# A change to a kernel

A Trainium2 kernel in Tile for eight cores. Each change is traced through the code before it is run; then its result is given, and at the end why.

## The reference

~~~python
import jax, jax.numpy as jnp
from jax import lax
import numpy as np
D_MODEL = 1024
BATCH = 1
SEQ = 512
DEPTH = 1
PLE_DIM = 256
CONV_WIDTH = 1024
CONV_K = 3
N_HEADS = 4
QK_DIM = 1024
V_DIM = 2048
DK = QK_DIM // N_HEADS
DV = V_DIM // N_HEADS
CHUNK = 64
EPS = 1e-6
SPLIT_SIZES = (CONV_WIDTH, CONV_WIDTH, CONV_WIDTH, CONV_WIDTH,
               QK_DIM, QK_DIM, V_DIM, V_DIM, V_DIM, N_HEADS, N_HEADS,
               D_MODEL, D_MODEL)
N_IN = sum(SPLIT_SIZES)
SPLIT_POINTS = tuple(int(s) for s in np.cumsum(SPLIT_SIZES)[:-1])
kernel_name = "hybrid_shortconv_mlstm_gated_merge"
def rmsnorm(x, g):
    xf = x.astype(jnp.float32)
    y = xf * lax.rsqrt(jnp.mean(xf * xf, axis=-1, keepdims=True) + EPS)
    return (y * g.astype(jnp.float32)).astype(x.dtype)
def causal_short_conv(u, w, b):
    s = u.shape[1]
    up = jnp.pad(u, ((0, 0), (CONV_K - 1, 0), (0, 0)))
    y = up[:, 0:s] * w[0]
    for j in range(1, CONV_K):
        y = y + up[:, j:j + s] * w[j]
    return y + b
def mlstm_chunkwise(q, k, v, i_raw, f_raw):
    bsz, s = q.shape[0], q.shape[1]
    nc = s // CHUNK
    f32 = jnp.float32
    def to_chunks(t):
        return t.astype(f32).reshape(bsz, nc, CHUNK, N_HEADS, -1).transpose(1, 0, 3, 2, 4)
    def gate_chunks(t):
        return t.astype(f32).reshape(bsz, nc, CHUNK, N_HEADS).transpose(1, 0, 3, 2)
    qc = to_chunks(q) * (DK ** -0.5)
    kc = to_chunks(k)
    vc = to_chunks(v)
    lic = gate_chunks(i_raw)
    lfc = jax.nn.log_sigmoid(gate_chunks(f_raw))
    mask = jnp.tril(jnp.ones((CHUNK, CHUNK), dtype=bool))
    def step(carry, xs):
        c_st, n_st, m_st = carry
        qq, kk, vv, li, lf = xs
        bcum = jnp.cumsum(lf, axis=-1)
        dmat = bcum[..., :, None] - bcum[..., None, :] + li[..., None, :]
        dmat = jnp.where(mask, dmat, -jnp.inf)
        a = bcum + m_st[..., None]
        m_row = jnp.maximum(a, jnp.max(dmat, axis=-1))
        sc = jnp.einsum('bhld,bhsd->bhls', qq, kk) * jnp.exp(dmat - m_row[..., None])
        inter = jnp.exp(a - m_row)
        num = (jnp.einsum('bhls,bhsv->bhlv', sc, vv)
               + inter[..., None] * jnp.einsum('bhld,bhdv->bhlv', qq, c_st))
        den = jnp.sum(sc, axis=-1) + inter * jnp.einsum('bhld,bhd->bhl', qq, n_st)
        h = num / jnp.maximum(jnp.abs(den), jnp.exp(-m_row))[..., None]
        b_last = bcum[..., -1]
        g = b_last[..., None] - bcum + li
        m_new = jnp.maximum(b_last + m_st, jnp.max(g, axis=-1))
        w = jnp.exp(g - m_new[..., None])
        decay = jnp.exp(b_last + m_st - m_new)
        c_new = decay[..., None, None] * c_st + jnp.einsum('bhsd,bhsv->bhdv', kk * w[..., None], vv)
        n_new = decay[..., None] * n_st + jnp.einsum('bhs,bhsd->bhd', w, kk)
        return (c_new, n_new, m_new), h
    init = (jnp.zeros((bsz, N_HEADS, DK, DV), f32),
            jnp.zeros((bsz, N_HEADS, DK), f32),
            jnp.full((bsz, N_HEADS), -jnp.inf, f32))
    _, hs = lax.scan(step, init, (qc, kc, vc, lic, lfc))
    return hs.transpose(1, 0, 3, 2, 4).reshape(bsz, s, N_HEADS, DV)
def setup_float32(seed: int = 0) -> dict:
    key = jax.random.key(0)
    ks = jax.random.split(key, 16)
    nrm = jax.random.normal
    f32 = jnp.float32
    x = nrm(ks[0], (BATCH, SEQ, D_MODEL), f32)
    p = nrm(ks[1], (DEPTH, BATCH, SEQ, PLE_DIM), f32)
    g_mix = 1.0 + 0.02 * nrm(ks[2], (DEPTH, D_MODEL), f32)
    w_in = nrm(ks[3], (DEPTH, D_MODEL, N_IN), f32) * D_MODEL ** -0.5
    conv_w = nrm(ks[4], (DEPTH, CONV_K, CONV_WIDTH), f32) * CONV_K ** -0.5
    conv_b = 0.02 * nrm(ks[5], (DEPTH, CONV_WIDTH), f32)
    w_a_out = nrm(ks[6], (DEPTH, CONV_WIDTH, D_MODEL), f32) * CONV_WIDTH ** -0.5
    gb_noise = 0.1 * nrm(ks[7], (DEPTH, 2 * N_HEADS), f32)
    f_offset = jnp.concatenate([jnp.zeros((N_HEADS,), f32), jnp.linspace(3.0, 6.0, N_HEADS, dtype=f32)])
    b_gates = gb_noise + f_offset
    g_head = 1.0 + 0.02 * nrm(ks[8], (DEPTH, V_DIM), f32)
    w_b_out = nrm(ks[9], (DEPTH, V_DIM, D_MODEL), f32) * V_DIM ** -0.5
    w_o = nrm(ks[10], (DEPTH, D_MODEL, D_MODEL), f32) * D_MODEL ** -0.5
    g_ple = 1.0 + 0.02 * nrm(ks[11], (DEPTH, D_MODEL), f32)
    w_ple_gate = nrm(ks[12], (DEPTH, D_MODEL, D_MODEL), f32) * D_MODEL ** -0.5
    w_ple = nrm(ks[13], (DEPTH, PLE_DIM, D_MODEL), f32) * PLE_DIM ** -0.5
    g_final = 1.0 + 0.02 * nrm(ks[14], (D_MODEL,), f32)
    return {"x": x, "p": p, "g_mix": g_mix, "w_in": w_in, "conv_w": conv_w,
            "conv_b": conv_b, "w_a_out": w_a_out, "b_gates": b_gates,
            "g_head": g_head, "w_b_out": w_b_out, "w_o": w_o, "g_ple": g_ple,
            "w_ple_gate": w_ple_gate, "w_ple": w_ple, "g_final": g_final}
def reference_float32(x, p, g_mix, w_in, conv_w, conv_b, w_a_out, b_gates, g_head,
              w_b_out, w_o, g_ple, w_ple_gate, w_ple, g_final):
    bsz, s = x.shape[0], x.shape[1]
    for l in range(DEPTH):
        hn = rmsnorm(x, g_mix[l])
        proj = jnp.einsum('bsd,de->bse', hn, w_in[l])
        (xa, ba, ca, za, q, k, v, o, zb, ig, fg, ga, gb) = jnp.split(proj, SPLIT_POINTS, axis=-1)
        ya = ba * causal_short_conv(ca * xa, conv_w[l], conv_b[l])
        ya = jnp.einsum('bsc,cd->bsd', ya * jax.nn.silu(za), w_a_out[l])
        ig = ig + b_gates[l, :N_HEADS]
        fg = fg + b_gates[l, N_HEADS:]
        hb = mlstm_chunkwise(q.reshape(bsz, s, N_HEADS, DK), k.reshape(bsz, s, N_HEADS, DK),
                             v.reshape(bsz, s, N_HEADS, DV), ig, fg)
        hb = rmsnorm(hb, g_head[l].reshape(N_HEADS, DV)).reshape(bsz, s, V_DIM).astype(x.dtype)
        yb = jax.nn.sigmoid(o) * hb * jax.nn.silu(zb)
        yb = jnp.einsum('bsv,vd->bsd', yb, w_b_out[l])
        merged = jax.nn.sigmoid(ga) * ya + jax.nn.sigmoid(gb) * yb
        x = x + jnp.einsum('bsd,de->bse', merged, w_o[l])
        gate = jax.nn.sigmoid(jnp.einsum('bsd,de->bse', rmsnorm(x, g_ple[l]), w_ple_gate[l]))
        x = x + gate * jnp.einsum('bsp,pd->bsd', p[l], w_ple[l])
    return rmsnorm(x, g_final)
_drawn_inputs = setup_float32
def setup_float32(seed=0):
    import zlib
    import numpy as np
    out = dict(_drawn_inputs(seed))
    spreads = {}
    factors = {'g_mix': 4.185,
     'conv_b': 44.696,
     'g_head': 64.0,
     'g_ple': 64.0,
     'g_final': 8.251,
     'p': 8.0,
     'w_ple_gate': 8.0,
     'w_ple': 8.0}
    for name, (base, spread) in spreads.items():
        noise = np.random.default_rng([zlib.crc32(name.encode()), seed]).standard_normal(out[name].shape)
        drawn = base * np.exp(spread * noise) if base else spread * noise
        out[name] = __import__('jax').numpy.asarray(drawn.astype(out[name].dtype))
    for name, factor in factors.items():
        out[name] = (out[name] * factor).astype(out[name].dtype)
    return out
def setup_inputs():
    return {k: jnp.asarray(v).astype(jnp.bfloat16) for k, v in setup_float32(0).items()}
def reference(**inputs):
    out = reference_float32(**{k: v.astype(jnp.float32) for k, v in inputs.items()})
    return jax.tree.map(lambda v: v.astype(jnp.bfloat16), out)
~~~

## The kernel

This version passes the check below.

~~~python
import math
from contextlib import ExitStack
import concourse.bass as bass
from concourse import mybir
from concourse.libnrt import PhysicalAddress, get_dma_mask_from_physical, logical_to_physical_core_id
F32 = mybir.dt.float32
F16 = mybir.dt.float16
BF16 = mybir.dt.bfloat16
ACT = mybir.ActivationFunctionType
OP = mybir.AluOpType
AX = mybir.AxisListType
ALL = ("core_a", "core_b", "hbm")
PAIRS = ("core_a", "core_b")
S, D, KB, TB, TL = 512, 1024, 8, 4, 64
EPS = 1e-6
NF = 12
NWARM = 11
OFF = dict(xa=0, ba=1024, ca=2048, za=3072, q=4096, k=5120, v=6144, o=8192, zb=10240,
           gates=12288, ga=12296, gb=13320)
def peer(arm, r):
    phys = logical_to_physical_core_id(arm.logical - arm.logical % 8 + r, arm.node_id_4, trn_type="TRN2")
    return PhysicalAddress.from_phys(phys), get_dma_mask_from_physical(int(arm) % 128, phys)
def send(cc, sem, arm, r, dst, src):
    pa, mask = peer(arm, r)
    cc.remote_dma(dst, src, remote_sem=sem, pid=pa.pnc, routing_id=pa.rid, dma_engine_mask=mask)
def input_shard_spec():
    return {
        "p": (None, None, ALL, None),
        "conv_w": (None, None, PAIRS),
        "conv_b": (None, PAIRS),
        "g_head": (None, ALL),
    }
def kernel(tc, ins, outs):
    nc = tc.nc
    pe, dve, act, pool, sp = nc.tensor, nc.vector, nc.scalar, nc.gpsimd, nc.sync
    ET = mybir.EngineType
    out = outs[0]
    win = ins["w_in"][0].rearrange("(k p) n -> p k n", p=128)
    ALLC = [list(range(8))]
    def after(later, earlier):
        tc.add_manual_dep(later.ins, earlier.ins.name,
                          mybir.DependencyInfo(mybir.DependencyClass.Sync, mybir.DependencyReason.DATA),
                          reason="load order")
    with ExitStack() as st:
        cp = st.enter_context(tc.sbuf_pool(name="const", bufs=1))
        wp = st.enter_context(tc.sbuf_pool(name="wts", bufs=1))
        bp = st.enter_context(tc.sbuf_pool(name="big", bufs=1))
        kp = st.enter_context(tc.sbuf_pool(name="work", bufs=2))
        pp = st.enter_context(tc.psum_pool(name="psum", bufs=8))
        st.enter_context(tc.manual_schedule(engines={ET.PE, ET.SP, ET.DVE, ET.Activation}))
        w1 = ExitStack()
        w1p = w1.enter_context(tc.sbuf_pool(name="w1", bufs=1))
        def psum(shape=(128, 512), dt=F32):
            return pp.tile(list(shape), dt, name="ps", tag="ps")
        def ft(nm, shape=(128, S)):
            return kp.tile(list(shape), F32, name=nm, tag="f", bufs=NF)
        u_snd = bp.tile([128, 8, 2, TL], BF16, name="u_snd")
        u_rcv = bp.tile([128, 8, 2, TL], BF16, name="u_rcv")
        ya_snd = bp.tile([128, 8, TL], BF16, name="ya_snd")
        ya_rcv = bp.tile([128, 8, TL], BF16, name="ya_rcv")
        sg_snd = bp.tile([128, 8, 2, TL], BF16, name="sg_snd")
        sg_rcv = bp.tile([128, 8, 2, TL], BF16, name="sg_rcv")
        st_snd = bp.tile([128, TB], F32, name="st_snd")
        st_rcv = bp.tile([128, 8, TB], F32, name="st_rcv")
        o_snd = bp.tile([TL, D], BF16, name="o_snd")
        yx = bp.tile([128, 2, S], BF16, name="yx")
        yx_rcv = bp.tile([128, S], BF16, name="yx_rcv")
        qk = bp.tile([128, 2, 2, S], F16, name="qk")
        cst = ExitStack()
        cc = cst.enter_context(tc.collective(replica_groups=ALLC, sems=6,
                                            shared_outs=[qk[:], yx_rcv[:], u_rcv[:], ya_rcv[:], sg_rcv[:], st_rcv[:]]))
        xt = w1p.tile([128, TB, D], BF16, name="xt")
        gmx = cp.tile([8, 128], BF16, name="gmx")
        for tb in range(TB):
            sp.dma_start(out=xt[:, tb, :], in_=ins["x"][0, tb * 128:(tb + 1) * 128, :])
            if tb == 0:
                sp.dma_start(out=gmx[:], in_=ins["g_mix"][0].rearrange("(a b) -> a b", b=128))
        act.preload_act_table_set("natural_log_exp_and_others")
        def index(eng):
            pid = eng.partition_id()
            return pid, (pid >> 1).with_bounds(min_val=0, max_val=3), (pid & 1).with_bounds(min_val=0, max_val=1)
        pid, hd, par = index(sp)
        _, _, par_act = index(act)
        loads = []
        def chain(ins_, depth):
            if len(loads) >= depth:
                after(ins_, loads[-depth])
            loads.append(ins_)
        wv = w1p.tile([128, KB, 264], BF16, name="wv")
        sp.dma_start(out=wv[:, :, 0:256], in_=win[:, :, bass.ds(OFF["v"] + pid * 256, 256)])
        sp.dma_start(out=wv[:, :, 256:264], in_=win[:, :, OFF["gates"]:OFF["gates"] + 8])
        bgb = cp.tile([128, 8], BF16, name="bgb")
        sp.dma_start(out=bgb[:], in_=ins["b_gates"][0:1, :].to_broadcast([128, 8]))
        def load_w(nm, off, n):
            w = w1p.tile([128, KB, n], BF16, name="w_" + nm)
            chain(sp.dma_start(out=w[:], in_=win[:, :, bass.ds(off, n)]), 4)
            return w
        wqk = load_w("qk", OFF["q"] + par * 1024 + hd * 256, 256)
        wo_ = load_w("o", OFF["o"] + pid * 256, 256)
        wzb = load_w("zb", OFF["zb"] + pid * 256, 256)
        vecs = cp.tile([128, 128], BF16, name="vecs")
        dve.memset(vecs[:], 0.0)
        sp.dma_start(out=vecs[0:8, :], in_=ins["g_ple"][0].rearrange("(a b) -> a b", b=128))
        sp.dma_start(out=vecs[8:14, :], in_=ins["conv_w"][0].rearrange("c (b p) -> (c b) p", p=128))
        sp.dma_start(out=vecs[14:16, :], in_=ins["conv_b"][0].rearrange("(b p) -> b p", p=128))
        sp.dma_start(out=vecs[16:18, :], in_=ins["g_head"][0].rearrange("(a b) -> a b", b=128))
        sp.dma_start(out=vecs[18:26, :], in_=ins["g_final"][:].rearrange("(a b) -> a b", b=128))
        GPLE, CW, GH, GF = 0, 8, 16, 18
        wc1 = load_w("c1", par * OFF["za"] + hd * 256, 256)
        wc2 = load_w("c2", ((pid + 1) & 1) * 1024 + (hd * 256 + 1024), 256)
        wgg = load_w("gg", OFF["ga"] + par * 1024 + hd * 256, 256)
        pown = cp.tile([TL, 256], BF16, name="pown")
        sp.dma_start(out=pown[:], in_=ins["p"][0, 0])
        wple = wp.tile([128, 2, D], BF16, name="wple")
        chain(sp.dma_start(out=wple[:], in_=ins["w_ple"][0].rearrange("(k p) n -> p k n", p=128)), 3)
        def load_full(nm, src, kb):
            w = wp.tile([128, kb, D], BF16, name="f_" + nm)
            v = src.rearrange("(k p) n -> p k n", p=128)
            for i in range(kb):
                chain(sp.dma_start(out=w[:, i, :], in_=v[:, i, :]), 4)
            return w
        wb = load_full("wb", ins["w_b_out"][0], 16)
        wa = load_full("wa", ins["w_a_out"][0], 8)
        wo = load_full("wo", ins["w_o"][0], 8)
        wg = load_full("wg", ins["w_ple_gate"][0], 8)
        warm = cp.tile([128, 512], BF16, name="warm")
        dve.memset(warm[:], 0.0)
        nhalf = cp.tile([128, 4], F32, name="nhalf")
        dve.memset(nhalf[:], -0.5)
        def ident(dt, nm):
            t = cp.tile([128, 128], dt, name=nm)
            dve.memset(t[:], 0.0)
            pool.affine_select(out=t[:], in_=t[:], compare_op=OP.not_equal, fill=1.0, base=0,
                               pattern=[[-1, 128]], channel_multiplier=1)
            return t
        idb = ident(BF16, "idb")
        id16 = ident(F16, "id16")
        id32 = ident(F32, "id32")
        mask = cp.tile([128, 128], F32, name="mask")
        dve.memset(mask[:], 0.0)
        pool.affine_select(out=mask[:], in_=mask[:], compare_op=OP.is_ge, fill=-1e30, base=0,
                           pattern=[[1, 128]], channel_multiplier=-1)
        tri = cp.tile([128, 128], F32, name="tri")
        dve.memset(tri[:], 1.0)
        pool.affine_select(out=tri[:], in_=tri[:], compare_op=OP.is_ge, fill=0.0, base=0,
                           pattern=[[1, 128]], channel_multiplier=-1)
        ones32 = cp.tile([128, 512], F32, name="ones32")
        dve.memset(ones32[:], 1.0)
        onesb = cp.tile([128, 128], BF16, name="onesb")
        dve.memset(onesb[:], 1.0)
        epsc = cp.tile([128, 1], F32, name="epsc")
        dve.memset(epsc[:], EPS)
        ups = [kp.tile([128, S + 2], F32, name="ups%d" % b, bufs=1) for b in range(2)]
        for b in range(2):
            dve.memset(ups[b][:, 0:2], 0.0)
        ctab = cp.tile([128, 2, 9], F32, name="ctab")
        dve.memset(ctab[:], 0.0)
        dve.memset(ctab[:, 1, 4:6], 0.5)
        dve.memset(ctab[:, 1, 8:9], 0.5)
        _, hd_dve, par_dve = index(dve)
        wps = psum()
        def warmup(n):
            for i in range(n):
                pe.matmul(wps[:], lhsT=warm[:, 0:128], rhs=warm[:], start=True, stop=True)
        warmup(8)
        gmp = psum((128, 8), BF16)
        pe.transpose(gmp[:], gmx[:], idb[0:8, 0:8])
        gmT = cp.tile([128, 8], F32, name="gmT")
        ss = kp.tile([128, TB], F32, name="ss", bufs=1)
        rr = kp.tile([128, TB], F32, name="rr", bufs=1)
        hT = bp.tile([128, KB, S], F16, name="hT")
        vsb = bp.tile([128, TB, 256], F16, name="vsb")
        gr = kp.tile([128, TB, 8], F32, name="gr", bufs=1)
        dgs = {}
        def sumsq(tb):
            junk = kp.tile([128, D], BF16, name="junk", tag="f", bufs=NF)
            act.activation(junk[:], xt[:, tb, :], ACT.Square, accum_out=ss[:, tb:tb + 1])
        def norm_r(tb):
            dve.tensor_scalar(rr[:, tb:tb + 1], ss[:, tb:tb + 1], 1.0 / D, EPS, op0=OP.mult, op1=OP.add)
            pool.tensor_tensor(rr[:, tb:tb + 1], rr[:, tb:tb + 1], nhalf[:, 0:1], op=OP.pow)
        def norm_d(tb):
            dgs[tb] = kp.tile([128, 128], F16, name="dg", bufs=4)
            dve.tensor_scalar(dgs[tb][:], id16[:], rr[:, tb:tb + 1], None, op0=OP.mult)
        def tr(tb, h):
            ps = psum((128, 4, 128))
            for k in range(4):
                kb = h * 4 + k
                pe.matmul(ps[:, k, :], lhsT=xt[:, tb, kb * 128:(kb + 1) * 128], rhs=dgs[tb][:],
                          start=True, stop=True)
            return ps
        def evac(tb, h, ps, eng):
            if eng is dve:
                dve.tensor_tensor(hT[:, h * 4:h * 4 + 4, tb * 128:(tb + 1) * 128], ps[:],
                                  gmT[:, h * 4:h * 4 + 4].unsqueeze(2).to_broadcast([128, 4, 128]), op=OP.mult)
            else:
                for k in range(4):
                    act.activation(hT[:, h * 4 + k, tb * 128:(tb + 1) * 128], ps[:, k, :], ACT.Copy,
                                   scale=gmT[:, h * 4 + k:h * 4 + k + 1])
        def vproj(tb):
            ps = psum((128, 264))
            for kb in range(KB):
                pe.matmul(ps[:], lhsT=hT[:, kb, tb * 128:(tb + 1) * 128], rhs=wv[:, kb, :],
                          start=kb == 0, stop=kb == KB - 1)
            return ps
        def vevac(tb, ps):
            dve.tensor_tensor(gr[:, tb, :], ps[:, 256:264], bgb[:], op=OP.add)
            act.copy(vsb[:, tb, :], ps[:, 0:256])
        for tb in range(TB):
            sumsq(tb)
        norm_r(0)
        dve.tensor_copy(gmT[:], gmp[:])
        norm_d(0)
        t00, t01 = tr(0, 0), tr(0, 1)
        for i in range(6):
            pe.matmul(wps[:, 0:256], lhsT=warm[:, 0:128], rhs=warm[:, 0:256], start=True, stop=True)
        norm_r(1)
        evac(0, 0, t00, dve)
        norm_d(1)
        t10, t11 = tr(1, 0), tr(1, 1)
        norm_r(2)
        evac(0, 1, t01, dve)
        evac(1, 1, t11, act)
        norm_d(2)
        v0 = vproj(0)
        t20, t21 = tr(2, 0), tr(2, 1)
        norm_r(3)
        evac(1, 0, t10, dve)
        norm_d(3)
        v1 = vproj(1)
        t30, t31 = tr(3, 0), tr(3, 1)
        evac(2, 0, t20, dve)
        evac(2, 1, t21, act)
        evac(3, 0, t30, dve)
        v2 = vproj(2)
        evac(3, 1, t31, dve)
        v3 = vproj(3)
        vevac(0, v0)
        vevac(1, v1)
        vevac(2, v2)
        vevac(3, v3)
        def proj(w, j=0, at=None, also=None):
            ps = psum()
            for kb in range(KB):
                if kb == at:
                    also()
                pe.matmul(ps[:], lhsT=w[:, kb, j * 128:(j + 1) * 128], rhs=hT[:, kb, :],
                          start=kb == 0, stop=kb == KB - 1)
            return ps
        il = kp.tile([128, 2, TB], F32, name="il", bufs=1)
        fr = kp.tile([128, TB], F32, name="fr", bufs=1)
        dve.tensor_copy(fr[:], gr[:, :, bass.ds(hd_dve + 4, 1)].squeeze(2))
        dve.tensor_copy(il[:, 0, :], gr[:, :, bass.ds(hd_dve, 1)].squeeze(2))
        fa = kp.tile([128, TB], F32, name="fa", bufs=1)
        act.activation(fa[:], fr[:], ACT.Abs)
        act.activation(fa[:], fa[:], ACT.Exp, scale=-1.0)
        act.activation(fa[:], fa[:], ACT.Ln, bias=1.0)
        dve.scalar_tensor_tensor(out=il[:, 1, :], in0=fr[:], scalar=0.0, in1=fa[:],
                                 op0=OP.min, op1=OP.subtract)
        lfb = kp.tile([128, TB], F32, name="lfb", bufs=1)
        dve.memset(lfb[:, 0:1], 0.0)
        dve.tensor_tensor_scan(lfb[:, 1:], ones32[:, 0:TB - 1], il[:, 1, 0:TB - 1], 0.0, op0=OP.mult, op1=OP.add)
        def gate_cols():
            pe.matmul(fps[:], lhsT=tri[:], rhs=il[:, 1, :], start=True, stop=False)
            pe.matmul(fps[:], lhsT=ones32[:, 0:128], rhs=lfb[:], start=False, stop=True)
        fps = psum((128, TB))
        def qkproj(j, **kw):
            act.copy(qk[:, bass.ds(par_act, 1), j, :].squeeze(1), proj(wqk, j, **kw)[:])
        qkproj(0, at=6, also=gate_cols)
        Fcol = kp.tile([128, TB], F32, name="Fcol", bufs=1)
        dve.tensor_copy(Fcol[:], fps[:])
        g = kp.tile([128, TB], F32, name="g", bufs=1)
        dve.tensor_tensor(g[:], il[:, 0, :], Fcol[:], op=OP.subtract)
        gc = kp.tile([128, TB], F32, name="gc", bufs=1)
        dve.tensor_scalar(gc[:], g[:], -math.log(16.0), None, op0=OP.add)
        gps = psum()
        def gate_rows():
            for tb in range(TB):
                pe.matmul(gps[:, tb * 128:(tb + 1) * 128], lhsT=g[:, tb:tb + 1].to_broadcast([128, 128]),
                          rhs=id32[:], start=True, stop=True)
        qkproj(1, at=1, also=gate_rows)
        M = ft("M")
        dve.tensor_tensor_scan(M[:], ones32[:], gps[:], -3.0e38, op0=OP.mult, op1=OP.max)
        nM = ft("nM", (128, TB, 128))
        dve.tensor_tensor(nM[:], mask[:].unsqueeze(1).to_broadcast([128, TB, 128]),
                          M[:].rearrange("p (a b) -> p a b", b=128), op=OP.subtract)
        for arm in tc.SwitchCoreId([ET.Pool], n=128):
            me = arm.logical % 8
            send(cc, cc.sems[4], arm, me ^ 1, qk[:, me & 1], qk[:, me & 1])
            cc.wait_inc(cc.sems[4], bin(peer(arm, me ^ 1)[1]).count("1"), acquire=[qk[:]])
        qT, kT = qk[:, 0], qk[:, 1]
        xown = bp.tile([128, D], BF16, name="xown")
        dve.tensor_copy(xown[:], xt[:, bass.ds(hd_dve, 1), :].squeeze(1))
        xsel = cp.tile([128, TL], BF16, name="xsel")
        dve.tensor_copy(xsel[:], idb[:, bass.ds(par_dve * TL, TL)])
        W = []
        for j in range(TB):
            w = ft("W%d" % j, (128, S - 128 * j))
            act.activation(w[:, 0:128], nM[:, j, :], ACT.Exp, bias=gc[:, j:j + 1])
            if j < TB - 1:
                act.activation(w[:, 128:], M[:, (j + 1) * 128:], ACT.Exp, bias=gc[:, j:j + 1], scale=-1.0)
            W.append(w)
        Mcol = kp.tile([128, TB], F32, name="Mcol", bufs=1)
        for j in range(TB):
            jk = kp.tile([128, 128], F32, name="jk")
            dve.scalar_tensor_tensor(out=jk[:], in0=M[:, j * 128:(j + 1) * 128], scalar=1.0, in1=id32[:],
                                     op0=OP.mult, op1=OP.mult, accum_out=Mcol[:, j:j + 1])
        dve.tensor_tensor(Mcol[:], Mcol[:], Fcol[:], op=OP.add)
        em = kp.tile([128, TB], F32, name="em", bufs=1)
        act.activation(em[:], Mcol[:], ACT.Exp, scale=-1.0)
        vps = psum((128, 128), BF16)
        pe.transpose(vps[:], vecs[:], idb[:])
        vec = cp.tile([128, 26], F32, name="vec")
        dve.tensor_copy(vec[:], vps[:, 0:26])
        dve.tensor_copy(ctab[:, 0, 0:8], vec[:, CW:CW + 8])
        csel = cp.tile([128, 9], F32, name="csel")
        dve.tensor_copy(csel[:], ctab[:, bass.ds(par_dve, 1), :].squeeze(1))
        gh4 = cp.tile([128, 2], F32, name="gh4")
        dve.tensor_scalar(gh4[:], vec[:, GH:GH + 2], 0.25, None, op0=OP.mult)
        to, tz, Bn = [None] * 2, [None] * 2, [None] * 2
        def gate_o(b):
            ps = proj(wo_, b)
            to[b] = ft("to")
            act.activation(to[b][:], ps[:], ACT.Tanh, scale=0.5)
        def gate_z(b, ps):
            tz[b] = ft("tz")
            act.activation(tz[b][:], ps[:], ACT.Tanh, scale=0.5)
        def gate_m(b, ps):
            dve.scalar_tensor_tensor(out=to[b][:], in0=to[b][:], scalar=1.0, in1=ps[:], op0=OP.add, op1=OP.mult)
            dve.scalar_tensor_tensor(out=tz[b][:], in0=tz[b][:], scalar=1.0, in1=to[b][:], op0=OP.add, op1=OP.mult)
        def gate_n(b):
            Bn[b] = ft("Bn")
            dve.scalar_tensor_tensor(out=Bn[b][:], in0=nps[b][:], scalar=gh4[:, b:b + 1], in1=tz[b][:],
                                     op0=OP.mult, op1=OP.mult)
        gate_o(0)
        pz = proj(wzb, 0)
        gate_z(0, pz)
        P = []
        for j in range(TB):
            n = S - 128 * j
            sps = psum((128, n))
            for d in range(2):
                pe.matmul(sps[:], lhsT=kT[:, d, j * 128:(j + 1) * 128], rhs=qT[:, d, j * 128:],
                          start=d == 0, stop=d == 1)
            pj = kp.tile([128, n], BF16, name="P%d" % j, bufs=1)
            dve.tensor_tensor(pj[:], sps[:], W[j][:], op=OP.mult)
            P.append(pj)
        gate_m(0, pz)
        gate_o(1)
        nps = [psum(), psum()]
        sqs = []
        for b in range(2):
            for j in range(TB):
                pe.matmul(nps[b][:, j * 128:], lhsT=vsb[:, j, b * 128:(b + 1) * 128], rhs=P[j][:],
                          start=j == 0, stop=j == TB - 1)
            sq = kp.tile([128, S], BF16, name="sq")
            act.activation(sq[:], nps[b][:], ACT.Square, scale=512.0 ** -0.5)
            sqs.append(sq)
        dps = psum((128, 2, TB))
        for tb in range(TB):
            for j in range(tb + 1):
                pe.matmul(dps[:, 0, tb:tb + 1], lhsT=P[j][:, (tb - j) * 128:(tb - j + 1) * 128], rhs=onesb[:, 0:1],
                          start=j == 0, stop=j == tb)
        da = kp.tile([128, TB], F32, name="da", bufs=1)
        act.activation(da[:], dps[:, 0, :], ACT.Abs)
        dve.tensor_tensor(da[:], da[:], em[:], op=OP.max)
        dm2 = kp.tile([128, TB], F32, name="dm2", bufs=1)
        dve.scalar_tensor_tensor(out=dm2[:], in0=da[:], scalar=0.5 * EPS, in1=da[:], op0=OP.mult, op1=OP.mult)
        gate_n(0)
        qps = psum((128, TB))
        def ssq():
            for tb in range(TB):
                for b in range(2):
                    pe.matmul(qps[:, tb:tb + 1], lhsT=sqs[b][:, tb * 128:(tb + 1) * 128], rhs=onesb[:, 0:1],
                              start=b == 0, stop=b == 1)
        pz = proj(wzb, 1, at=6, also=ssq)
        dve.tensor_tensor(st_snd[:], qps[:], dm2[:], op=OP.add)
        inc = cc.remote_dma_broadcast_einops(st_rcv[:], st_snd[:], remote_sem=cc.sems[0], repeat="R p c -> S p R c")
        cc.wait_inc(cc.sems[0], inc, acquire=[st_rcv[:]])
        gate_z(1, pz)
        gate_m(1, pz)
        gate_n(1)
        yc = [None] * 2
        def conv_a(b, ps):
            t = ft("ct")
            act.activation(t[:], ps[:], ACT.Tanh, scale=csel[:, 8:9])
            dve.scalar_tensor_tensor(out=t[:], in0=t[:], scalar=1.0, in1=ps[:], op0=OP.add, op1=OP.mult)
            return t
        def conv_u(b, t, ps):
            dve.tensor_tensor(ups[b][:, 2:], ps[:], t[:], op=OP.mult)
            yc[b] = ft("yc")
            act.activation(yc[b][:], ups[b][:, 0:S], ACT.Identity, scale=csel[:, b:b + 1], bias=csel[:, 6 + b:7 + b])
        def conv_y(b):
            dve.scalar_tensor_tensor(out=yc[b][:], in0=ups[b][:, 1:1 + S], scalar=csel[:, 2 + b:3 + b],
                                     in1=yc[b][:], op0=OP.mult, op1=OP.add)
            dve.scalar_tensor_tensor(out=yx[:, b, :], in0=ups[b][:, 2:2 + S], scalar=csel[:, 4 + b:5 + b],
                                     in1=yc[b][:], op0=OP.mult, op1=OP.add)
        ct = conv_a(0, proj(wc1, 0))
        ps = proj(wc2, 0)
        rh = kp.tile([128, TB], F32, name="rh", bufs=1)
        h2 = (hd_dve * 2).with_bounds(min_val=0, max_val=6)
        h3 = (hd_dve * 2 + 1).with_bounds(min_val=1, max_val=7)
        dve.tensor_tensor(rh[:], st_rcv[:, bass.ds(h2, 1), :].squeeze(1), st_rcv[:, bass.ds(h3, 1), :].squeeze(1),
                          op=OP.add)
        pool.tensor_tensor(rh[:], rh[:], nhalf[:], op=OP.pow)
        conv_u(0, ct, ps)
        d32 = [kp.tile([128, 128], F32, name="d32", bufs=4) for _ in range(TB)]
        for tb in range(TB):
            (dve if tb < 2 else pool).tensor_scalar(d32[tb][:], id32[:], rh[:, tb:tb + 1], None, op0=OP.mult)
        ps = proj(wc1, 1)
        conv_y(0)
        ct = conv_a(1, ps)
        rps = psum()
        for tb in range(TB):
            pe.matmul(rps[:, tb * 128:(tb + 1) * 128], lhsT=ones32[:, 0:128], rhs=d32[tb][:], start=True, stop=True)
        rhb = ft("rhb")
        act.copy(rhb[:], rps[:])
        for b in range(2):
            dve.tensor_tensor(u_snd[:, :, b, :], Bn[b][:].rearrange("p (s t) -> p s t", t=TL),
                              rhb[:].rearrange("p (s t) -> p s t", t=TL), op=OP.mult)
        inc = cc.remote_dma_broadcast_einops(u_rcv[:], u_snd[:], remote_sem=cc.sems[1],
                                             rearrange="R p S b t -> S p R b t")
        cc.wait_inc(cc.sems[1], inc, acquire=[u_rcv[:]])
        conv_u(1, ct, proj(wc2, 1))
        conv_y(1)
        for arm in tc.SwitchCoreId([ET.Pool], n=128):
            me = arm.logical % 8
            send(cc, cc.sems[5], arm, me ^ 1, yx_rcv[:], yx[:, (me & 1) ^ 1])
            cc.wait_inc(cc.sems[5], bin(peer(arm, me ^ 1)[1]).count("1"), acquire=[yx_rcv[:]])
        ptp = psum((128, 2, TL), BF16)
        for j in range(2):
            pe.transpose(ptp[:, j, :], pown[:, j * 128:(j + 1) * 128], idb[0:TL, 0:TL])
        pT = kp.tile([128, 2, TL], BF16, name="pT", bufs=1)
        dve.tensor_copy(pT[:], ptp[:])
        for j in range(2):
            ps = proj(wgg, j)
            tg = ft("tg")
            act.activation(tg[:], ps[:], ACT.Tanh, scale=0.5)
            dve.tensor_scalar(sg_snd[:, :, j, :], tg[:].rearrange("p (s t) -> p s t", t=TL), 0.5, 0.5,
                              op0=OP.mult, op1=OP.add)
        inc = cc.remote_dma_broadcast_einops(sg_rcv[:], sg_snd[:], remote_sem=cc.sems[3],
                                             rearrange="R p S j t -> S p R j t")
        cc.wait_inc(cc.sems[3], inc, acquire=[sg_rcv[:]])
        dve.tensor_tensor(ya_snd[:].rearrange("p s t -> p (s t)"), yx[:, bass.ds(par_dve, 1), :].squeeze(1),
                          yx_rcv[:], op=OP.mult)
        inc = cc.remote_dma_broadcast_einops(ya_rcv[:], ya_snd[:], remote_sem=cc.sems[2],
                                             rearrange="R p S t -> S p R t")
        cc.wait_inc(cc.sems[2], inc, acquire=[ya_rcv[:]])
        sgv = sg_rcv[:].rearrange("p (h g) j t -> p g h j t", g=2)
        dgf = cp.tile([128, KB, 128], BF16, name="dgf")
        for m in range(KB):
            dve.tensor_scalar(dgf[:, m, :], idb[:], vec[:, GF + m:GF + m + 1], None, op0=OP.mult)
        cst.close()
        w1.close()
        op_ = st.enter_context(tc.sbuf_pool(name="o", bufs=1, reuse_waits="tile"))
        o_rcv = op_.tile([TL, 8, D], BF16, name="o_rcv")
        c2 = st.enter_context(tc.collective(replica_groups=ALLC, sems=1, shared_outs=[o_rcv[:]]))
        H = 4
        def halves():
            return [psum((128, H, TL)) for _ in range(2)]
        x1p = halves()
        for m in range(KB):
            pe.matmul(x1p[m // H][:, m % H, :], lhsT=xown[:, m * 128:(m + 1) * 128], rhs=xsel[:],
                      start=m % H == 0, stop=False, skip_group_check=True)
        plp = psum((128, KB, TL))
        for m in range(KB):
            for j in range(2):
                pe.matmul(plp[:, m, :], lhsT=wple[:, j, m * 128:(m + 1) * 128], rhs=pT[:, j, :],
                          start=j == 0, stop=j == 1)
        plh = ft("plh", (128, KB, TL))
        act.activation(plh[:], plp[:], ACT.Copy, scale=0.5)
        act.preload_act_table_set("natural_log_exp_and_others")
        ybp = halves()
        for m in range(KB):
            for r in range(8):
                for b in range(2):
                    pe.matmul(ybp[m // H][:, m % H, :], lhsT=wb[:, r * 2 + b, m * 128:(m + 1) * 128],
                              rhs=u_rcv[:, r, b, :], start=r == 0 and b == 0, stop=r == 7 and b == 1)
        yap = halves()
        def mul_g(nm, src, gate, h):
            t = ft(nm, (128, H, TL))
            dve.tensor_tensor(t[:].rearrange("p (a j) t -> p a j t", j=2),
                              src[h][:].rearrange("p (a j) t -> p a j t", j=2),
                              sgv[:, gate, 2 * h:2 * h + 2], op=OP.mult)
            return t
        mg = [kp.tile([128, H, TL], BF16, name="mg%d" % h, bufs=1) for h in range(2)]
        m2 = [mul_g("m2%d" % h, ybp, 1, h) for h in range(2)]
        for m in range(KB):
            h = m // H
            for r in range(8):
                pe.matmul(yap[h][:, m % H, :], lhsT=wa[:, r, m * 128:(m + 1) * 128], rhs=ya_rcv[:, r, :],
                          start=r == 0, stop=r == 7)
            if m % H == H - 1:
                m1 = mul_g("m1%d" % h, yap, 0, h)
                dve.tensor_tensor(mg[h][:], m1[:], m2[h][:], op=OP.add)
        for h in range(2):
            for m in range(KB):
                for r in range(H):
                    pe.matmul(x1p[m // H][:, m % H, :], lhsT=wo[:, h * H + r, m * 128:(m + 1) * 128],
                              rhs=mg[h][:, r, :], start=False, stop=h == 1 and r == H - 1, skip_group_check=True)
        xg = [kp.tile([128, H, TL], BF16, name="xg%d" % h, bufs=1) for h in range(2)]
        sq1 = [kp.tile([128, H, TL], BF16, name="sq1%d" % h, bufs=1) for h in range(2)]
        xpl = [ft("xpl%d" % h, (128, H, TL)) for h in range(2)]
        zp = [psum((128, 2, TL)) for _ in range(4)]
        r1b = psum((128, TL))
        r1s = kp.tile([128, TL], F32, name="r1s", bufs=1)
        def scale_x(h):
            dve.tensor_tensor(xg[h][:], x1p[h][:], vec[:, GPLE + h * H:GPLE + (h + 1) * H].unsqueeze(2)
                              .to_broadcast([128, H, TL]), op=OP.mult)
        def sq_x(h):
            act.activation(sq1[h][:], x1p[h][:], ACT.Square)
        def zmm(m, h):
            for r in range(H):
                pe.matmul(zp[m // 2][:, m % 2, :], lhsT=wg[:, h * H + r, m * 128:(m + 1) * 128],
                          rhs=xg[h][:, r, :], start=h == 0 and m % 2 == 0 and r == 0,
                          stop=h == 1 and r == H - 1, skip_group_check=True)
        scale_x(0)
        sq_x(1)
        scale_x(1)
        sq_x(0)
        for m in range(4):
            zmm(m, 0)
        for m in range(KB):
            mm_ = (m + H) % KB
            pe.matmul(r1b[:], lhsT=onesb[:], rhs=sq1[mm_ // H][:, mm_ % H, :], start=m == 0, stop=m == KB - 1)
        act.activation(r1s[:], r1b[:], ACT.Ln, scale=1.0 / D, bias=epsc[:])
        act.activation(r1s[:], r1s[:], ACT.Exp, scale=-0.5)
        act.preload_act_table_set("exp_and_others")
        dve.tensor_tensor(xpl[0][:], x1p[0][:], plh[:, 0:H, :], op=OP.add)
        dve.tensor_tensor(xpl[1][:], x1p[1][:], plh[:, H:2 * H, :], op=OP.add)
        for m in range(4, 8):
            zmm(m, 0)
        for m in range(KB):
            zmm(m, 1)
        zr = [kp.tile([128, 2, TL], F32, name="zr", bufs=4) for _ in range(4)]
        x2s = [kp.tile([128, 2, TL], BF16, name="x2", bufs=4) for _ in range(4)]
        sq2s = [kp.tile([128, 2, TL], BF16, name="sq2", bufs=4) for _ in range(4)]
        def z_a(i):
            dve.tensor_tensor(zr[i][:], zp[i][:], r1s[:].unsqueeze(1).to_broadcast([128, 2, TL]), op=OP.mult)
            act.activation(zr[i][:], zr[i][:], ACT.Tanh, scale=0.5)
        def z_b(i):
            dve.tensor_tensor(zr[i][:], zr[i][:], plh[:, 2 * i:2 * i + 2, :], op=OP.mult)
            (pool if i < 2 else dve).tensor_tensor(x2s[i][:], zr[i][:], xpl[i // 2][:, (i % 2) * 2:(i % 2) * 2 + 2, :], op=OP.add)
        def z_c(i):
            act.activation(sq2s[i][:], x2s[i][:], ACT.Square)
        z_a(0)
        z_a(1)
        z_b(0)
        z_a(2)
        z_c(0)
        z_b(1)
        z_a(3)
        z_c(1)
        z_b(2)
        z_c(2)
        z_b(3)
        z_c(3)
        otp = [psum((TL, 512)) for _ in range(2)]
        r2c = psum((TL, 1))
        for i in range(4):
            for j in range(2):
                m = 2 * i + j
                pe.matmul(otp[m // 4][:, (m % 4) * 128:(m % 4 + 1) * 128], lhsT=x2s[i][:, j, :], rhs=dgf[:, m, :],
                          start=True, stop=True)
            for j in range(2):
                pe.matmul(r2c[:], lhsT=sq2s[i][:, j, :], rhs=onesb[:, 0:1], start=i == 0 and j == 0,
                          stop=i == 3 and j == 1)
        r2 = kp.tile([TL, 1], F32, name="r2", bufs=1)
        dve.tensor_scalar(r2[:], r2c[:], 1.0 / D, EPS, op0=OP.mult, op1=OP.add)
        pool.tensor_tensor(r2[:], r2[:], nhalf[0:TL, 0:1], op=OP.pow)
        dve.tensor_scalar(o_snd[:, 0:512], otp[0][:], r2[:], None, op0=OP.mult)
        act.activation(o_snd[:, 512:], otp[1][:], ACT.Copy, scale=r2[:])
        for arm in tc.SwitchCoreId([ET.Pool], n=128):
            me = arm.logical % 8
            send(c2, c2.sems[0], arm, 0, o_rcv[:, me], o_snd[:])
            if me == 0:
                n = 0
                for r in range(8):
                    n += bin(get_dma_mask_from_physical(
                        logical_to_physical_core_id(arm.logical + r, arm.node_id_4, trn_type="TRN2"),
                        int(arm) % 128)).count("1")
                c2.wait_inc(c2.sems[0], n, acquire=[o_rcv[:]])
        with tc.If(pid == 0):
            sp.dma_start(out=out[0].rearrange("(r p) f -> p r f", p=TL), in_=o_rcv[:])
~~~

## The check

Each version is built for the chip and then run in the instruction-level simulator with its race detector on. The run must end, and the outputs must be finite and agree with the reference within bounds. A version can fail by a data race, a semaphore race, a deadlock, NaN or inf, wrong values, a read of memory that it has not written, or a refusal by the build. The simulator fills memory that was never written with NaN and refuses most reads of bytes that still belong to an earlier tile. Tile gives a tile its slot at its first write; tiles of one tag take their slots in the order in which the code first writes them, while other ready work may be reordered; a deadlock over slots is found when the kernel is built.

## Change 1, to the kernel above

~~~diff
--- before.py
+++ after.py
@@ -81,14 +81,18 @@
             return pid, (pid >> 1).with_bounds(min_val=0, max_val=3), (pid & 1).with_bounds(min_val=0, max_val=1)
         pid, hd, par = index(sp)
         _, _, par_act = index(act)
+        wgt = wp.tile([128, KB, D], BF16, name="f_wg")
+        xT = wgt[:, 0:4, :].rearrange("p a (b t) -> p (a b) t", t=S)
         loads = []
         def chain(ins_, depth):
             if len(loads) >= depth:
                 after(ins_, loads[-depth])
             loads.append(ins_)
         wv = w1p.tile([128, KB, 264], BF16, name="wv")
-        sp.dma_start(out=wv[:, :, 0:256], in_=win[:, :, bass.ds(OFF["v"] + pid * 256, 256)])
+        voff = OFF["v"] + pid * 256
+        sp.dma_start(out=wv[:, 0:4, 0:256], in_=win[:, 0:4, bass.ds(voff, 256)])
         sp.dma_start(out=wv[:, :, 256:264], in_=win[:, :, OFF["gates"]:OFF["gates"] + 8])
+        sp.dma_start(out=wv[:, 4:8, 0:256], in_=win[:, 4:8, bass.ds(voff, 256)])
         bgb = cp.tile([128, 8], BF16, name="bgb")
         sp.dma_start(out=bgb[:], in_=ins["b_gates"][0:1, :].to_broadcast([128, 8]))
         def load_w(nm, off, n):
@@ -113,8 +117,9 @@
         sp.dma_start(out=pown[:], in_=ins["p"][0, 0])
         wple = wp.tile([128, 2, D], BF16, name="wple")
         chain(sp.dma_start(out=wple[:], in_=ins["w_ple"][0].rearrange("(k p) n -> p k n", p=128)), 3)
-        def load_full(nm, src, kb):
-            w = wp.tile([128, kb, D], BF16, name="f_" + nm)
+        def load_full(nm, src, kb, w=None):
+            if w is None:
+                w = wp.tile([128, kb, D], BF16, name="f_" + nm)
             v = src.rearrange("(k p) n -> p k n", p=128)
             for i in range(kb):
                 chain(sp.dma_start(out=w[:, i, :], in_=v[:, i, :]), 4)
@@ -122,7 +127,6 @@
         wb = load_full("wb", ins["w_b_out"][0], 16)
         wa = load_full("wa", ins["w_a_out"][0], 8)
         wo = load_full("wo", ins["w_o"][0], 8)
-        wg = load_full("wg", ins["w_ple_gate"][0], 8)
         warm = cp.tile([128, 512], BF16, name="warm")
         dve.memset(warm[:], 0.0)
         nhalf = cp.tile([128, 4], F32, name="nhalf")
@@ -146,6 +150,8 @@
                            pattern=[[1, 128]], channel_multiplier=-1)
         ones32 = cp.tile([128, 512], F32, name="ones32")
         dve.memset(ones32[:], 1.0)
+        ones16 = cp.tile([128, 128], F16, name="ones16")
+        dve.memset(ones16[:], 1.0)
         onesb = cp.tile([128, 128], BF16, name="onesb")
         dve.memset(onesb[:], 1.0)
         epsc = cp.tile([128, 1], F32, name="epsc")
@@ -162,13 +168,14 @@
         def warmup(n):
             for i in range(n):
                 pe.matmul(wps[:], lhsT=warm[:, 0:128], rhs=warm[:], start=True, stop=True)
-        warmup(8)
+        warmup(5)
         gmp = psum((128, 8), BF16)
         pe.transpose(gmp[:], gmx[:], idb[0:8, 0:8])
         gmT = cp.tile([128, 8], F32, name="gmT")
         ss = kp.tile([128, TB], F32, name="ss", bufs=1)
         rr = kp.tile([128, TB], F32, name="rr", bufs=1)
         hT = bp.tile([128, KB, S], F16, name="hT")
+        rb = kp.tile([128, S], F16, name="rb", bufs=1)
         vsb = bp.tile([128, TB, 256], F16, name="vsb")
         gr = kp.tile([128, TB, 8], F32, name="gr", bufs=1)
         dgs = {}
@@ -185,59 +192,78 @@
             ps = psum((128, 4, 128))
             for k in range(4):
                 kb = h * 4 + k
-                pe.matmul(ps[:, k, :], lhsT=xt[:, tb, kb * 128:(kb + 1) * 128], rhs=dgs[tb][:],
+                pe.matmul(ps[:, k, :], lhsT=xt[:, tb, kb * 128:(kb + 1) * 128], rhs=idb[:],
                           start=True, stop=True)
             return ps
         def evac(tb, h, ps, eng):
             if eng is dve:
-                dve.tensor_tensor(hT[:, h * 4:h * 4 + 4, tb * 128:(tb + 1) * 128], ps[:],
+                dve.tensor_tensor(xT[:, h * 4:h * 4 + 4, tb * 128:(tb + 1) * 128], ps[:],
                                   gmT[:, h * 4:h * 4 + 4].unsqueeze(2).to_broadcast([128, 4, 128]), op=OP.mult)
             else:
                 for k in range(4):
-                    act.activation(hT[:, h * 4 + k, tb * 128:(tb + 1) * 128], ps[:, k, :], ACT.Copy,
+                    act.activation(xT[:, h * 4 + k, tb * 128:(tb + 1) * 128], ps[:, k, :], ACT.Copy,
                                    scale=gmT[:, h * 4 + k:h * 4 + k + 1])
-        def vproj(tb):
-            ps = psum((128, 264))
-            for kb in range(KB):
-                pe.matmul(ps[:], lhsT=hT[:, kb, tb * 128:(tb + 1) * 128], rhs=wv[:, kb, :],
+        def vproj(tb, ps, k0, k1):
+            for kb in range(k0, k1):
+                pe.matmul(ps[:], lhsT=xT[:, kb, tb * 128:(tb + 1) * 128], rhs=wv[:, kb, :],
                           start=kb == 0, stop=kb == KB - 1)
-            return ps
+        def gevac(tb, ps):
+            dve.scalar_tensor_tensor(out=gr[:, tb, :], in0=ps[:, 256:264], scalar=rr[:, tb:tb + 1], in1=bgb[:],
+                                     op0=OP.mult, op1=OP.add)
         def vevac(tb, ps):
-            dve.tensor_tensor(gr[:, tb, :], ps[:, 256:264], bgb[:], op=OP.add)
-            act.copy(vsb[:, tb, :], ps[:, 0:256])
+            act.activation(vsb[:, tb, :], ps[:, 0:256], ACT.Copy, scale=rr[:, tb:tb + 1])
+        def rrow(tb):
+            pe.matmul(rbp[:, tb * 128:(tb + 1) * 128], lhsT=ones16[:], rhs=dgs[tb][:], start=True, stop=True)
+        def scale_h(kb):
+            dve.tensor_tensor(hT[:, kb, :], xT[:, kb, :], rb[:], op=OP.mult)
         for tb in range(TB):
             sumsq(tb)
+        dve.tensor_copy(gmT[:], gmp[:])
+        t0 = tr(0, 0), tr(0, 1)
+        evac(0, 0, t0[0], dve)
+        evac(0, 1, t0[1], dve)
+        pe.matmul(wps[:, 0:256], lhsT=warm[:, 0:128], rhs=warm[:, 0:256], start=True, stop=True)
+        t1 = tr(1, 0), tr(1, 1)
         norm_r(0)
-        dve.tensor_copy(gmT[:], gmp[:])
-        norm_d(0)
-        t00, t01 = tr(0, 0), tr(0, 1)
-        for i in range(6):
-            pe.matmul(wps[:, 0:256], lhsT=warm[:, 0:128], rhs=warm[:, 0:256], start=True, stop=True)
+        evac(1, 0, t1[0], dve)
+        evac(1, 1, t1[1], dve)
+        t2 = tr(2, 0), tr(2, 1)
         norm_r(1)
-        evac(0, 0, t00, dve)
-        norm_d(1)
-        t10, t11 = tr(1, 0), tr(1, 1)
+        evac(2, 0, t2[0], dve)
+        t3 = tr(3, 0), tr(3, 1)
         norm_r(2)
-        evac(0, 1, t01, dve)
-        evac(1, 1, t11, act)
-        norm_d(2)
-        v0 = vproj(0)
-        t20, t21 = tr(2, 0), tr(2, 1)
+        evac(2, 1, t2[1], dve)
+        evac(3, 1, t3[1], act)
+        v = [psum((128, 264)) for _ in range(TB)]
+        rbp = psum()
+        vproj(0, v[0], 0, 4)
+        vproj(1, v[1], 0, 4)
         norm_r(3)
-        evac(1, 0, t10, dve)
-        norm_d(3)
-        v1 = vproj(1)
-        t30, t31 = tr(3, 0), tr(3, 1)
-        evac(2, 0, t20, dve)
-        evac(2, 1, t21, act)
-        evac(3, 0, t30, dve)
-        v2 = vproj(2)
-        evac(3, 1, t31, dve)
-        v3 = vproj(3)
-        vevac(0, v0)
-        vevac(1, v1)
-        vevac(2, v2)
-        vevac(3, v3)
+        evac(3, 0, t3[0], dve)
+        for tb in range(TB):
+            norm_d(tb)
+        vproj(0, v[0], 4, 8)
+        vproj(1, v[1], 4, 8)
+        for tb in range(TB):
+            rrow(tb)
+        act.copy(rb[:], rbp[:])
+        vproj(2, v[2], 0, 8)
+        gevac(0, v[0])
+        vevac(0, v[0])
+        gevac(1, v[1])
+        vevac(1, v[1])
+        vproj(3, v[3], 0, 8)
+        for kb in range(4):
+            scale_h(kb)
+        gevac(2, v[2])
+        vevac(2, v[2])
+        for kb in range(4, 6):
+            scale_h(kb)
+        gevac(3, v[3])
+        vevac(3, v[3])
+        for kb in range(6, 8):
+            scale_h(kb)
+        wg = load_full("wg", ins["w_ple_gate"][0], 8, wgt)
         def proj(w, j=0, at=None, also=None):
             ps = psum()
             for kb in range(KB):
~~~

### Trace

1. Hunks in order.
 - The tile `wgt` [128,8,1024] BF16 is made early, with `xT` as a view of its first four rows. The `wv` load is split in two, with the gate columns between.
 - `load_full` takes an optional tile. The wg load moves below the `vproj` and `scale_h` calls.
 - New tiles are `ones16` (F16) and `rb` (F16 [128,512]). The warm-up falls from 8 matmuls to 5.
 - `tr` multiplies by `idb` instead of `dgs`, and `evac` writes `xT` instead of `hT`.
 - `vproj` is split over kb and reads `xT`. `gevac` and `vevac` apply `rr`.
 - `rrow` and `scale_h` build `rb` and `hT`. The order of calls on PE, DVE and ACT is rewritten. PSUM tag "ps" (8 slots) is touched throughout.

2. Does the view cover legal bytes? `wgt[:, 0:4, :]` is [128,4,1024]. `"p a (b t) -> p (a b) t", t=S` gives b=2, t=512, so the shape is [128,8,512], with a stepping 1024 and b stepping 512. These merge into one step of 512. kb=0 is elements 0..511, kb=3 is 1536..2047, kb=7 is 3584..4095, the end of row 3. All steps run along the partition, so the rule on later dims is met.

3. Is `wv` fully written? The three DMAs cover [0:4, 0:256], [0:8, 256:264] and [4:8, 0:256], which together are all 8×264. `voff` holds the expression used before, and the gate columns are disjoint from the rest. Tile tracks the reads in `vproj` against all three.

4. Is the algebra the same? `tr` gives out = xt.T @ I, so ps[d, t] = x[t, d], and `evac` multiplies by gmT[d]. Thus xT = x·g, without r. `vproj` gives (x·g)@W with tokens on partitions, and rr[:, tb] is per token on partitions. `vevac` scales by it. `gevac` computes `(ps*rr)+bgb`, which is the gate plus its bias, added after scaling. For q, k and the rest, tokens lie on the free axis. `rrow` sums ones16[k,m]·dg[k,n] over k, and dg is diag(rr), so every row m holds rr[n]. `rb` is r broadcast over partitions, and hT = xT·rb = x·g·r. The result equals the old `hT` up to rounding.

5. Are all xT bytes written before they are read? The calls are evac(0,0), (0,1), (1,0), (1,1), (2,0), (2,1) on DVE, (3,1) on ACT and (3,0) on DVE: eight blocks, each [4 kb × 128 tokens]. `vproj(0,v[0],0,4)` needs (0,0), and `vproj(1,..,4,8)` needs (1,1). `vproj(3,..)` needs (3,0) and (3,1). All precede it in code, so Tile sees each as a read after a write. `scale_h(kb)` reads all 512 tokens, after all eight. hT for kb 0..7 is written by ranges 0–3, 4–5 and 6–7, before `proj`.

6. PSUM slots and deadlock. First writes in order: wps, gmp, t0a, t0b, t1a, t1b, t2a, t2b fill 8. t3a and t3b need two back: wps has its last access at the `wps[:, 0:256]` matmul, before t1, and gmp has its last at `dve.tensor_copy(gmT[:], gmp[:])`, which is DVE's first step in this stretch and needs only PE's earlier transpose. v0 and v1, then rbp, first written in `rrow`, then v2 and v3 need five more; t0a, t0b, t1a, t1b and t2a come free with their evacuations. The DVE evacuations of those need only transposes that PE has already issued. So no cycle there.

7. Cross-engine order. DVE runs evac(0,*), norm_r(0), evac(1,*), norm_r(1), and so on to evac(3,0) and norm_d 0..3. norm_r(tb) needs ACT's sumsq(tb), and all four are first on ACT. norm_d needs Pool's pow, which needs DVE's tensor_scalar from earlier. PE's `rrow` needs norm_d; DVE up to norm_d waits on nothing PE does after t3. ACT then does evac(3,1), `act.copy(rb[:], rbp[:])` and vevac 0..3. DVE's gevac(0) needs v0 finished at kb 7, earlier than `rrow` on PE. scale_h needs `rb`, after `rrow`. No cycle is formed.

8. Could interleaved groups clear each other's bits? v0 and v1 are open together, with `start=kb == 0` each, but two live tiles have separate banks ([128,264] F32 is 1056 bytes, padded to a bank). The Trainium skill's PSUM page limits a start's clearing to one bank. `rrow` has four starts in rbp's bank; each is a complete one-matmul group, and only bits, not data, are cleared. Nothing accumulates afterwards.

9. PSUM sharing between engines: gevac(0) on DVE and vevac(0) on ACT both read v0's bank. Tile serializes any same-bank pair of two engines within a tensor, so no collision follows.

10. Operand legality. `gevac` has one PSUM tensor input, an F32 [128,1] scalar and a BF16 SBUF tensor, so the limit of one PSUM input holds. `scale_h` has BF16 and F16 inputs from partition 0; the Vector engine converts to fp32. `rrow` is F16 by F16, and `vproj` is BF16 by BF16. `vevac` uses Copy with a pointer scale, a form that the ACT `evac` also has. No DMA or Pool operand is in PSUM.

11. The wg reload. `load_full("wg", ..., wgt)` writes rows 0..3 over xT. Its readers are vproj on PE and scale_h on DVE, all earlier in code, so Tile's write-after-read dependency holds the DMA. Rows 4..7 have no earlier user. The SP queue stalls there, and what remains on SP is the output store, on which none of those readers depends. `loads[-4]` names the wo loads. `zmm` reads `wg`, which is the returned `wgt`.

12. `dgs` has `bufs=4`, and four are live: enough. rr columns are disjoint by tb, and each is rewritten by Pool before norm_d, gevac or vevac reads it.

13. Space, growth 256 + 1024 bytes. With 32-byte padding:
 - const 9,280
 - wts 4,096 + 32,768 + 3×16,384 = 86,016
 - big 31,904
 - work 46,752 (tag f 24,576; ups 4,160; rb 1,024; the rest 16,992)
 - w1 8,192 + 4,224 + 6×4,096 = 36,992

 The sum is 210,944. 224 KiB less 16 KiB is about 208 KiB, leaving about 1,900 bytes. `o_rcv` (16,384) comes after w1 closes. It fits, unless the collective context takes room, which the printed lines do not show.

14. Is rounding harmful? xT is BF16, about 0.1% rms per element, where hT had F16. Projections sum 1024 independent errors, so each carries about 0.1%. Gate inputs of size about 4 shift by about 0.005. P, u_snd, ya_snd, mg and xg are already BF16, with errors of the same size, and the wide gate z feels xg's rounding already. F16 range is ample for `rb` near 1. The bounds are not printed; the added error is comparable to the present one.

15. Weighing. No order, slot or operand fault was found. The riskiest access is the wg DMA over xT, closed by its issue after the last `scale_h` with Tile's tracking on the same tile `wgt`. The residual doubts are the BF16 rounding of xT and the about 1,900 bytes of spare space. The forecast is a pass.

Verdict before the run: it passes the check (chance of passing: 83 in 100).

### Result

The version passed the check.

## Why change 1 passed

A near version gave wrong values:

~~~text
AssertionError: relative error 2.827162e-01 > 2e-2
assert 0.28271622820800435 < 0.02
~~~

From that version to this one:

~~~diff
--- before.py
+++ after.py
@@ -128,5 +128,4 @@
         wa = load_full("wa", ins["w_a_out"][0], 8)
         wo = load_full("wo", ins["w_o"][0], 8)
-        wg = load_full("wg", ins["w_ple_gate"][0], 8, wgt)
         warm = cp.tile([128, 512], BF16, name="warm")
         dve.memset(warm[:], 0.0)
@@ -265,4 +264,5 @@
         for kb in range(6, 8):
             scale_h(kb)
+        wg = load_full("wg", ins["w_ple_gate"][0], 8, wgt)
         def proj(w, j=0, at=None, also=None):
             ps = psum()
~~~

The riskiest place is one tile with two uses. `xT = wgt[:, 0:4, :]...` puts the transposed activations in rows 0 to 3 of the tile that later holds `w_ple_gate`. It holds because `wg = load_full("wg", ins["w_ple_gate"][0], 8, wgt)` stands after the last `scale_h(kb)`. Every `evac` write and every `vproj` and `scale_h` read of `xT` then precedes the load in code. Tile derives its dependencies from that order, so the DMAs into rows 0 to 3 wait for those readers, and `zmm` meets weights.

The near version differs only in where that line stands: beside the `wo` load, before the `evac` calls. Tile then orders the other way: the weights land first, and `evac` overwrites rows 0 to 3 with activations. `vproj` and `scale_h` still read the right data, but `zmm(m, 0)` takes `wg[:, h * H + r, ...]` with h = 0, rows 0 to 3, which now hold `xT`. The gate is finite and wrong. This fits `relative error 2.827162e-01 > 2e-2`; the message names no tile, but the one moved line is the only difference. Every access was ordered, so the failure was wrong values. The rule comes from the language's dependency tracking and the code's order; the message shows the cost of breaking it.

On a chip. No chip run of this version is shown, and a pass in the simulator leaves that open.

The trace in hindsight. The forecast was right. Step 11 decided it, with step 5 fixing that all eight `xT` blocks are written before `scale_h`; the near run bears step 11 out.

One statement in step 11 is false: "`loads[-4]` names the wo loads". That holds only for i = 0 to 3 of the wg load; for i = 4 to 7 it names the first four wg loads. So rows 4 to 7 are also held behind the reload of rows 0 to 3. The verdict is unaffected.

Step 13 recounts to 210,944 bytes, about 1,900 under the limit of about 208 KiB. It left the collective context's room open, and the build settles that it fits. Step 14 rested on an estimate against bounds not printed there; the pass settles that BF16 `xT` stays within them for these inputs.

To carry over. When a weight tile's bytes are borrowed as scratch, check that the weight load stands in the code after the scratch's last reader. Tile orders accesses by code order, so a load placed before the scratch's writes is silently overwritten rather than reported as a race.
